# A change to a kernel

A Trainium2 kernel in raw Bass. Each change is traced through the code before it is run; then its result is given, and at the end why.

## The inputs

From the reference program:

~~~python
D_MODEL = 1024
BATCH = 1
SEQ = 256
DEPTH = 1
CHUNK = 64
Q_BLOCK = 128
SB_HEADS = 8
SB_HEAD_DIM = 64
SB_WIDTH = SB_HEADS * SB_HEAD_DIM
RW_HEADS = 8
RW_HEAD_DIM = 64
RW_WIDTH = RW_HEADS * RW_HEAD_DIM
W_LORA = 64
A_LORA = 64
G_LORA = 128
GN_EPS = RW_HEAD_DIM * 1e-5
N_BRANCH = 2
SB_COLS = 3 * SB_WIDTH
RW_COLS = 3 * RW_WIDTH + W_LORA + A_LORA + G_LORA
GATE_COLS = N_BRANCH * D_MODEL
IN_COLS = SB_COLS + RW_COLS + GATE_COLS
D_FF = ((8 * D_MODEL + 3 * 256 - 1) // (3 * 256)) * 256
RMS_EPS = 1e-6
D_MIX = D_MODEL
POOL_WIDTH = D_MIX // 4
POOL_WINDOWS = (2, 4, 8, 16)
N_POOL_GROUPS = len(POOL_WINDOWS)
POOL_GROUP_DIM = POOL_WIDTH // N_POOL_GROUPS
SSD_WIDTH = D_MIX - POOL_WIDTH
SSD_HEAD_DIM = 64
SSD_HEADS = SSD_WIDTH // SSD_HEAD_DIM
SSD_GROUPS = 4
SSD_HEADS_PER_GROUP = SSD_HEADS // SSD_GROUPS
SSD_STATE = 128
SSD_CONV = 4
SSD_CHUNK = 128
SSD_CONV_DIM = SSD_WIDTH + 2 * SSD_GROUPS * SSD_STATE
N_EXPERT_GROUPS = 4
EXPERTS_PER_GROUP = 8
TOP_K = 2
def setup_inputs(seed=0):
    out = dict(first_inputs(seed))
    for name, value in second_inputs(seed + 1).items():
        if name != "x":
            out[name + "_2"] = value
    return out
def setup_inputs(seed=0):
    import zlib
    import numpy as np
    out = dict(_drawn_inputs(seed))
    spreads = {}
    factors = {'lnx_b': 3.911, 'conv_b_2': 3.17, 'b_group_2': 8.0, 'b_router_2': 4.998, 'd_skip_2': 3.068}
    for name, (base, spread) in spreads.items():
        noise = np.random.default_rng([zlib.crc32(name.encode()), seed]).standard_normal(out[name].shape)
        drawn = base * np.exp(spread * noise) if base else spread * noise
        out[name] = __import__('jax').numpy.asarray(drawn.astype(out[name].dtype))
    for name, factor in factors.items():
        out[name] = (out[name] * factor).astype(out[name].dtype)
    return out
~~~

## The kernel

This version passes the check below. Parts that the changes do not touch are left out, as marked.

~~~python
import numpy as np
import concourse.bass as bass
from concourse import mybir
from contextlib import ExitStack
F32 = mybir.dt.float32
F32R = mybir.dt.float32r
U8 = mybir.dt.uint8
I32 = mybir.dt.int32
ALU = mybir.AluOpType
ACT = mybir.ActivationFunctionType
AX = mybir.AxisListType
P = 128
# ... lines 13 to 15 left out
KD = D // P
# ... lines 17 to 241 left out
        w, first, last = width[name]
# ... lines 243 to 252 left out
def build(nc, A, out):
    BANK = plan_banks()
    ctx = ExitStack()
    with ctx:
        sems = {}
        def S(name):
            if name not in sems:
                sems[name] = ctx.enter_context(nc.semaphore(name))
            return sems[name]
# ... lines 262 to 380 left out
        for c, last in enumerate((("qk", 1), ("qk", 3), ("v", 1))):
# ... lines 382 to 392 left out
        stream("sb_out", [(0, cols(A["w_sb_out"][0], 0, D))], ("sem", "sb_used", 1))
# ... lines 394 to 401 left out
        for c in range(n_down):
            stream(("down", c), [(0, cols(A["w_ffn_down"][0][DOWN_K[c] * P:DOWN_K[c + 1] * P, :], 0, D))],
                   ("dn", 1, 1) if c == n_down - 1 else ("sem", "down_used", c + 1))
# ... lines 405 to 414 left out
        for n, (key, parts, last) in enumerate(W):
# ... lines 416 to 433 left out
            parts = [p for q, p, _ in W if q == key][0]
            return SLOTS[key][0], sum(src.shape[1] * src.shape[2] for _, src in parts)
        def high_of(n):
            return (hi_rw if n < N_RW else hi)[n % 3]
        def parts_view(key, pattern, **dims):
            n = split_at[key]
            r, words = split_words(n)
            return [x.rearrange(pattern, **dims) for x in (high_of(n)[:, 0:words], ring_lo[:, r, 0:words])]
        def low_part(eng, n, c0, c1):
            r, _ = split_words(n)
            return eng.tensor_tensor(ring_lo[:, r, c0:c1], ring[:, r, c0:c1], high_of(n)[:, c0:c1].bitcast(F32), ALU.subtract)
        def consumed(eng, last):
            if last[0] == "sem":
                eng.wait_ge(S(last[1]), last[2])
            else:
                filled(eng, last)
        WHOLE_NORM = {0: 1, 1: 2, 2: 3, 6: 4}
        EP = EXPERTS // 2
        LEADING = 4
        w13_full = [S(f"w13_full{c}") for c in range(KD // 2)]
        w2_full = [[S(f"w2_full{q}{c}") for c in range(KE // 2)] for q in range(2)]
        base = ring[:, :, :].rearrange("p r w -> p (r w)")
        w13s = [[x.rearrange("p (k c) -> p k c", k=4) for x in two]
                for two in ([base[:, n * SLOT:(n + 1) * SLOT] for n in range(2)], [B(f"ew13_{n}") for n in range(2)])]
        w2s = [[[base[:, 2 * SLOT + c * SLOT // 2:2 * SLOT + (c + 1) * SLOT // 2] for c in range(2)], [B(f"ew2_{4 + c}") for c in range(2)]],
               [[B(f"ew2_{2 * x + c}") for c in range(2)] for x in range(2)]]
        w2s = [[[c.rearrange("p (k c) -> p k c", k=2) for c in x] for x in q] for q in w2s]
        w13_d = A["w13_2"][0].rearrange("e (p k) c -> p e k c", p=P)
        w2_d = A["w2_2"][0].rearrange("e (p k) c -> p e k c", p=P)
        x_tok = A["x"][0].rearrange("(i p) d -> p i d", p=P)
        out_tok = out[0].rearrange("(i p) d -> p i d", p=P)
        block = ctx.enter_context(nc.Block())
        @block.sync
        def _(sp):
            sp.dma_start(xres[:, :, :], x_tok).then_inc(S("x_in"), 16)
            def parameters(t):
                a = 0
                for name, r in PAR[t]:
                    src = A[name].rearrange("x y z -> (x y z)") if len(A[name].shape) == 3 else \
                        A[name].rearrange("x y -> (x y)")
                    sp.dma_start(parrow[a:a + r, t, :], src.rearrange("(r c) -> r c", c=P)).then_inc(S(f"par_in{t}"), 16)
                    a += r
            parameters(0)
            sp.dma_start(con[:, 0:P], A["consts"][:, 0:P]).then_inc(S("ident_in"), 16)
            freed_by = {}
            def bcast(dst, src, n):
                return sp.dma_start(dst, src.partition_broadcast(P)).then_inc(S(n), 16)
            for n, (key, parts, last) in enumerate(W):
                r = n % RING
                if n == 2:
                    sp.dma_start(con[:, P:NCONST], A["consts"][:, P:NCONST]).then_inc(S("con_in"), 16)
                    for t in range(1, NPAR):
                        parameters(t)
                if n == 3:
                    sp.dma_start(wua[0:64, :], A["w_up"][0]).then_inc(S("small_in"), 16)
                    sp.dma_start(wua[64:128, :], A["a_up"][0]).then_inc(S("small_in"), 16)
                    sp.dma_start(gup[:, :], A["g_up"][0]).then_inc(S("small_in"), 16)
                    sp.dma_start(B("lvlf"), A["levels"]).then_inc(S("lvl_in"), 16)
                if key == ("ada", 0):
                    bcast(g1, A["b_ada_2"][0, 2 * D:3 * D], "gate_in")
                    bcast(g2, A["b_ada_2"][0, 5 * D:6 * D], "gate_in")
                    sp.dma_start(b_perm, A["b_ada_2"][0, 3 * D:5 * D].rearrange("(s p k) -> p s k", s=2, k=KD)
                                 ).then_inc(S("gate_in"), 16)
                if key == ("ada", 3):
                    bcast(dtb, A["dt_bias_2"][0], "router_in")
                    sp.dma_start(wgr[:, :, 0:EG], A["w_group_2"][0].rearrange("(p k) c -> p k c", p=P)).then_inc(S("router_in"), 16)
                    sp.dma_start(wgr[:, :, EG:36], A["w_router_2"][0].rearrange("(p k) c -> p k c", p=P)).then_inc(S("router_in"), 16)
                    bcast(rbias[:, 0:EG], A["b_group_2"][0], "router_in")
                    bcast(rbias[:, EG:36], A["b_router_2"][0], "par2_in")
                    bcast(alog, A["a_log_2"][0], "par2_in")
                    bcast(dsk, A["d_skip_2"][0], "par2_in")
                if r in freed_by:
                    consumed(sp, freed_by[r])
                for c0, src in parts:
                    k, w = src.shape[1], src.shape[2]
                    dst = ring[:, r, c0:c0 + k * w].rearrange("p (k c) -> p k c", k=k)
                    sp.dma_start(dst, src).then_inc(slot_full[r], 16)
                freed_by[r] = last
            def load_w13(p, c, x):
                e = p * 2 + x
# ... lines 514 to 519 stand in the diff
                             w2_d[:, bass.ds(e, 1), 2 * c:2 * c + 2, :].rearrange("p e k c -> p (e k) c")
                             ).then_inc(w2_full[q][c], 16)
            sp.wait_ge(S("gms"), NT)
            drained(sp, ("pm",))
            for x in (1, 0):
                if x == 0:
                    for c in range(KE // 2):
                        for y in range(2):
# ... lines 528 to 534 stand in the diff
            def next_w13(p):
                for c in range(KD // 2):
# ... lines 537 to 551 stand in the diff
                    next_w13(it * 2 + (LEADING + 1 + q))
                    next_w2(it * 2 + (LEADING + q), q, it * 4 + 2 * (LEADING + q))
            for i in range(NT):
                for n in range(2):
                    if (i, n) != (1, 1):
                        sp.wait_ge(S("y_out"), 2 * i + n + 1)
                        sp.dma_start(out_tok[:, i, n * 512:(n + 1) * 512], xres[:, i, n * 512:(n + 1) * 512]).then_inc(S("stored"), 16)
            sp.wait_ge(S("stored"), 16 * 2 * NT)
        @block.tensor
        def _(pe):
            mm = nc.tensor.matmul
            ident = K("ident")
            def keep_busy(ps, n):
                for _ in range(n):
                    mm(ps[:, 0:512], ident, con[:, 0:512], start=True, stop=True)
            def norm_transposes(s):
                for kk in range(4):
                    ps = write(pe, ("hT", s, kk))
                    if kk == 0:
                        keep_busy(ps, (0, 7)[s])
                    for k2 in range(2):
                        for i in range(NT):
                            if kk == 0 and k2 == 0:
                                pe.wait_ge(S("xn"), 2 * s + i + 1)
                            k = 2 * kk + k2
                            last = nc.tensor.transpose(ps[:, (k2 * NT + i) * P:(k2 * NT + i + 1) * P],
                                                       xn[s][:, i, k * P:(k + 1) * P], ident)
                    last.then_inc(*full(("hT", s, kk)))
            def normed(s, k):
                if k % 2 == 0:
                    drained(pe, ("hT", s, k // 2))
            def feature_major(key, wkey, m0, m_in_slot, first=None):
                ps = write(pe, key)
                w = slot_view(wkey, KD)
                for j in range(2):
                    for k in range(KD):
                        if first is not None and j == 0:
                            normed(first, k)
                        c = (m_in_slot + j) * P
                        last = mm(ps[:, j * SEQ:(j + 1) * SEQ], w[:, k, c:c + P], hT[:, k, :],
                                  start=(k == 0), stop=(k == KD - 1))
                last.then_inc(*full(key))
            def token_major(key, wkey, i, lhs, nk=KD):
                ps = write(pe, key)
                w = slot_view(wkey, nk)
                for k in range(nk):
                    last = mm(ps[:, 0:512], lhs[k][:, i * P:(i + 1) * P], w[:, k, 0:512],
                              start=(k == 0), stop=(k == nk - 1))
                last.then_inc(*full(key))
            def halved(key):
                n = split_at[key]
                if n < BY_TWO:
                    pe.wait_ge(S("low"), n + 1)
                else:
                    pe.wait_ge(S("in2_low"), 2 * (n - BY_TWO) + 2)
            def by_parts(ps, a, b, start, stop):
                mm(ps, a[0], b[0], start=start, stop=False)
                mm(ps, a[0], b[1], start=False, stop=False)
                return mm(ps, a[1], b[0], start=False, stop=stop)
            def token_major_by_parts(key, wkey, i, high, low, ready):
                ps = write(pe, key)
                w = parts_view(wkey, "p (k c) -> p k c", k=KD)
                for k in range(KD):
                    ready(k)
                    last = by_parts(ps[:, 0:512], [x(k)[:, i * P:(i + 1) * P] for x in (high, low)], [x[:, k, :] for x in w],
                                    k == 0, k == KD - 1)
                last.then_inc(*full(key))
            def feature_major_by_parts(key, wkey, m_in_slot, x_hi, x_lo):
                ps = write(pe, key)
                w = parts_view(wkey, "p (k c) -> p k c", k=KD)
                for h in range(2):
                    c = (m_in_slot + h) * P
                    for k in range(KD):
                        last = by_parts(ps[:, h * SEQ:(h + 1) * SEQ], [x[:, k, c:c + P] for x in w], (x_hi[:, k, :], x_lo[:, k, :]),
                                        k == 0, k == KD - 1)
                last.then_inc(*full(key))
            pe.wait_ge(S("ident_in"), 16)
            def to_columns(t):
                rows = sum(r for _, r in PAR[t])
                pe.wait_ge(S(f"par_in{t}"), 16 * len(PAR[t]))
# ... lines 632 to 654 left out
            def spread(name, sem):
                pe.wait_ge(S(sem), 1)
# ... lines 657 to 1111 left out
            ada_chunk(8)
            for i in range(NT):
                pe.wait_ge(S("ys"), i + 1)
                for a in range(2):
                    transposes(("mt", i, a), [(c, ys[:, i, (4 * a + c) * P:(4 * a + c + 1) * P])
                                              for c in range(4 if a == 0 else 2)])
                if i == 0:
                    ada_sum(8)
                    drained(pe, ("pm",))
                else:
                    ada_chunk(9)
                for a in range(2):
                    drained(pe, ("mt", i, a))
                for n in range(2):
                    arrived(pe, ("out2", n))
                    token_major(("mx", i, n), ("out2", n), i, [mixT[:, k, :] for k in range(KD)])
                    if (i, n) == (1, 0):
                        ada_sum(9)
            def last_transposes(i):
                for c in range(4):
                    ps = write(pe, ("x5", i, c))
                    if c == 0:
                        pe.wait_ge(S("xn"), 6 + i + 1)
                    for k2 in range(2):
                        k = 2 * c + k2
                        last = nc.tensor.transpose(ps[:, k2 * P:(k2 + 1) * P], xn[3][:, i, k * P:(k + 1) * P], ident)
                    last.then_inc(*full(("x5", i, c)))
            last_transposes(0)
            pe.wait_ge(S("router_in"), 16 * 4)
            logits = write(pe, ("rt",))
            for i in range(NT):
                for k in range(KD):
                    if k % 2 == 0:
                        drained(pe, ("x5", i, k // 2))
                    last = mm(logits[:, i * 64:i * 64 + 36], hT[:, k, i * P:(i + 1) * P], wgr[:, k, :], start=(k == 0),
                              stop=(k == KD - 1))
                if i == 0:
                    keep_busy(write(pe, ("x5", 1, 0)), 2)
                    last_transposes(1)
            last.then_inc(*full(("rt",)))
            ps = write(pe, ("rk",))
            keep_busy(ps, 5)
            pe.wait_ge(S("chosen"), 1)
            sel = rtb[4][:, 0:NT * EXPERTS].rearrange("p (i c) -> p i c", i=NT)
            for n, terms in enumerate(((("strict", 0),), (("ones", 0), ("strict", 1)), (("ones", 0), ("ones", 1)))):
                for j, (name, i) in enumerate(terms):
                    last = mm(ps[:, n * EXPERTS:(n + 1) * EXPERTS], K(name), sel[:, i, :], start=(j == 0),
                              stop=(j == len(terms) - 1))
            last.then_inc(*full(("rk",)))
            spare_bank = (BANK["rk",][0] + 1) % 8
            pe.wait_ge(bank_free[spare_bank], max(t for bb, t in BANK.values() if bb == spare_bank) + 1)
            keep_busy(bank[spare_bank], 2)
            for b in range(8):
                uses = max(t for bb, t in BANK.values() if bb == b) + 1
                pe.wait_ge(bank_free[b], uses)
            def clear_sums():
                pe.wait_ge(S("zero"), 1)
                for b in range(4):
                    mm(bank[b][:, 0:512], rs[0:1, 0:1].to_broadcast([1, P]), gtmp[0:1, 0:512], start=True, stop=False,
                       skip_group_check=True)
            def residual_sums():
                pe.wait_ge(S("x_new"), 6)
                for i in range(NT):
                    for n in range(2):
                        mm(bank[2 * i + n][:, 0:512], ident, xres[:, i, n * 512:(n + 1) * 512], start=True, stop=False,
                           skip_group_check=True)
            def gather(half, b0):
                for k in range(4 * half, 4 * half + 4):
                    b = bank[b0 + (k % 4) // 2]
                    for i in range(NT):
                        for x in (x_hi, x_lo):
                            last = mm(b[:, (k % 2) * SEQ:(k % 2 + 1) * SEQ], x[:, i, k * P:(k + 1) * P], one[:, i, :],
                                      start=(i == 0 and x is x_hi), stop=(i == NT - 1 and x is x_lo))
                    if k % 2:
                        last.then_inc(S("gathered"), 1)
            def both(b, x):
                return bank[b][x * CAP:(x + 1) * CAP, 0:512]
            def hidden(p, q, quads):
                pe.wait_ge(S("hg"), quads * 4)
                if not isinstance(p, int) or p > 0:
# ... lines 1192 to 1203 stand in the diff
                for f in range(KE):
                    last = nc.tensor.transpose(bank[6][:, f * P:(f + 1) * P], ac[:, 0, f * P:(f + 1) * P], ident)
                last.then_inc(S("turns"), 1)
            def turn_weights(q, quads):
                pe.wait_ge(S("onew"), quads)
                for i in range(NT):
                    last = nc.tensor.transpose(bank[7][:, i * P:(i + 1) * P], onew[:, i, q, :], ident)
                last.then_inc(S("w_turns"), 1)
            def expert_out(p, q, turn):
                pe.wait_ge(S("ac_turned"), p + 1)
                for c in range(KE // 2):
                    pe.wait_ge(w2_full[q][c], turn * 32 + 32)
                    for n in range(2):
                        for f in (2 * c, 2 * c + 1):
                            for x in range(2):
                                last = mm(both(4 + n, x), acT[:, 0, f, x * CAP:(x + 1) * CAP],
                                          w2s[q][x][f // 2][:, f % 2, n * 512:(n + 1) * 512], start=(f == 0), stop=(f == KE - 1))
                        if c == KE // 2 - 1 and n == 0:
                            last.then_inc(S("y_first"), 1)
                    last.then_inc(S("w2_used"), 1)
            def combine(p):
                pe.wait_ge(S("y_low"), p * 2 + 2)
                pe.wait_ge(S("w_turned"), p + 1)
                for i in range(NT):
                    for n in range(2):
                        for y in (y_hi[n], y_lo[:, n, :]):
                            last = mm(bank[2 * i + n][:, 0:512], oneT[:, i * P:(i + 1) * P], y, start=False, stop=False,
                                      skip_group_check=True)
                    if isinstance(p, int) and p == EP - 1:
                        last.then_inc(S("summed"), 1)
            pe.wait_ge(S("x_split"), NT)
            pe.wait_ge(S("one"), 1)
            gather(0, 4)
            gather(1, 6)
            pe.wait_ge(S("crowded"), 1)
            many = pe.value_load(crowded[0:1, 0:1])
            with pe.If(many < 1):
                hidden(0, 0, 1)
                residual_sums()
                turn_ac(0)
                turn_weights(0, 1)
                expert_out(0, 0, 0)
                with pe.Fori(0, EP // 2 - 1) as it:
                    p = it * 2 + 1
                    hidden(p, 1, it + 1)
                    pe.wait_ge(S("one"), it + 2)
                    pe.wait_ge(S("y_slots"), p * 2)
                    gather(0, 4)
                    turn_ac(p)
                    combine(p - 1)
                    pe.wait_ge(S("hg"), it * 4 + 6)
                    gather(1, 4)
                    turn_weights(1, it + 1)
                    pe.wait_ge(S("hg"), it * 4 + 8)
                    expert_out(p, 1, it)
                    p = it * 2 + 2
                    hidden(p, 0, it + 2)
                    combine(p - 1)
                    turn_ac(p)
                    turn_weights(0, it + 2)
                    expert_out(p, 0, it + 1)
                hidden(EP - 1, 1, EP // 2)
                combine(EP - 2)
                turn_ac(EP - 1)
                turn_weights(1, EP // 2)
                expert_out(EP - 1, 1, EP // 2 - 1)
                keep_busy(bank[6], 3)
                combine(EP - 1)
            with pe.Else():
                clear_sums()
                with pe.Fori(0, EP // 2) as two:
# ... lines 1275 to 1281 stand in the diff
                                    for k in range(KD):
                                        last = mm(bank[4 + 2 * i + half][:, 0:512], hT[:, k, i * P:(i + 1) * P],
                                                  w13s[x][k // 4][:, k % 4, half * EF:(half + 1) * EF], start=(k == 0), stop=(k == KD - 1))
                                    last.then_inc(S("hidden"), 1)
                            for i in range(NT):
                                pe.wait_ge(S("act_out"), it * 4 + (2 * x + i + 1))
                                for f in range(KE):
                                    last = nc.tensor.transpose(bank[4 + 2 * i][:, f * P:(f + 1) * P],
                                                               ac[:, i, f * P:(f + 1) * P], ident)
                                last.then_inc(S("turns"), 1)
                            for c in range(KE // 2):
                                pe.wait_ge(w2_full[q][c], two * 32 + 32)
                            for i in range(NT):
                                pe.wait_ge(S("turned"), it * 4 + (2 * x + i + 1))
                                for n in range(2):
                                    for f in range(KE):
# ... lines 1298 to 1305 stand in the diff
            def bcast(dst, src, n):
                return act.dma_start(dst, src.partition_broadcast(P)).then_inc(S(n), 16)
            squares = [0]
            def next_square():
                if squares[0]:
                    act.wait_ge(S("sq"), squares[0])
                squares[0] += 1
            def pre_norm(n, ready, dump):
                for i in range(NT):
                    ready(i)
                    next_square()
                    A_(dump, xres[:, i, :], ACT.Square, accum_out=ss[n][:, i:i + 1]).then_inc(S("sq"), 1)
            def root(n):
                act.wait_ge(S("ms"), WHOLE_NORM[n])
                A_(sd[n][:, 0:NT], ms[n][:, 0:NT], ACT.Sqrt).then_inc(S("sd"), 1)
            def load_root(n):
                act.wait_ge(S("sd"), 1)
                A_(spare[:, n:n + 1], sd[0][:, 0:1], ACT.Sqrt)
            def transposed(s, scale, bias):
                for kk in (0, 2):
                    ps = filled(act, ("hT", s, kk))
                    for k2 in range(2):
                        k = 2 * kk + k2
                        kw = {"bias": bias(k)} if bias else {}
                        ins = A_(hT[:, k, :], ps[:, k2 * SEQ:(k2 + 1) * SEQ], ACT.Identity, scale=scale(k), **kw)
                    ins.then_inc(*free(("hT", s, kk)))
            def post_norm(n, name):
                for j in range(4):
                    half, i = (j // 2, j % 2) if name == "mo" else (j % 2, j // 2)
                    ps = filled(act, (name, i, half))
                    next_square()
                    A_(junk[:, 0:512], ps[:, :], ACT.Square, accum_out=ss[n][:, 2 * i + half:2 * i + half + 1]
                       ).then_inc(S("sq"), 1)
                root(n)
            def high_half(n, a):
                if a == 0:
                    arrived(act, SPLIT[n][0])
                    if n >= 3:
                        consumed(act, SPLIT[n - 3][1])
                r, words = split_words(n)
                f = slice(a * words // 2, (a + 1) * words // 2)
                A_(high_of(n)[:, f], ring[:, r, f], ACT.Copy).then_inc(S("high"), 1)
            def high_parts(n):
                for a in range(2):
                    high_half(n, a)
            def transposed_high(s, scale, bias):
                for kk in range(4):
                    ps = filled(act, ("hT", s, kk))
                    for k2 in range(2):
                        k = 2 * kk + k2
                        kw = {"bias": bias(k)} if bias else {}
                        ins = A_(hT_hi[s][:, k, :], ps[:, k2 * SEQ:(k2 + 1) * SEQ], ACT.Identity, scale=scale(k), **kw)
                    ins.then_inc(S("h_high"), 1)
            pre_norm(0, lambda i: act.wait_ge(S("x_in"), 16), junk)
            root(0)
            drained(act, ("par", 0))
            transposed(0, lambda k: par("norm_mix_pre", k), None)
            for kk in range(4):
                drained(act, ("hT", 0, kk))
            A_(hT_hi[0][:, :, :], hT[:, :, :], ACT.Copy).then_inc(S("h0_high"), 1)
            high_parts(0)
            act.wait_ge(S("omu"), 1)
            def shifted(m):
                if m < 4:
                    return rT[:, m, :]
                if m < 8:
                    return kT[:, m - 4, :]
                return vT[:, m - 8, :] if m < 12 else lora[:, m - 12, :]
            for j in RW_ORDER:
                ps = filled(act, ("rw", j))
                for h in range(2):
                    ins = A_(shifted(2 * j + h), ps[:, h * SEQ:(h + 1) * SEQ], ACT.Identity, scale=omu[:, 2 * j + h:2 * j + h + 1])
                ins.then_inc(S("rw_own"), 1)
                if j == 6:
                    high_parts(1)
                    for t in range(1, NPAR):
                        drained(act, ("par", t))
                    drained(act, ("rw", 6))
                    A_(lora[0:64, 0, :], lora[0:64, 0, :], ACT.Tanh).then_inc(S("lora"), 1)
                    A_(lora[:, 1, :], lora[:, 1, :], ACT.Sigmoid).then_inc(S("lora"), 1)
# ... lines 1386 to 1663 left out
            with act.If(many < 1):
# ... lines 1665 to 1671 left out
                def silu(p):
                    act.wait_ge(S("w13_used"), p * 4 + 4)
# ... lines 1674 to 1688 left out
                with act.Fori(0, EP // 2 - 1) as it:
# ... lines 1690 to 1697 left out
            with act.Else():
                with act.Fori(0, EP) as it:
# ... lines 1700 to 1749 left out
        def _(dve):
# ... lines 1751 to 2299 left out
            def of_quad(buf, t):
                return buf[:, bass.ds(t * 8, 8)].unsqueeze(2).to_broadcast([P, 4 * NT, CAP])
# ... lines 2302 to 2331 left out
            with dve.If(many < 1):
# ... lines 2333 to 2336 left out
                def weigh(t):
                    dve.wait_ge(S("one"), t + 1)
                    if not isinstance(t, int) or t > 0:
# ... lines 2340 to 2376 left out
                with dve.Fori(0, EP // 2 - 2) as it:
# ... lines 2378 to 2393 left out
            with dve.Else():
                with dve.Fori(0, EP) as it:
                    for x in range(2):
                        for i in range(NT):
                            dve.wait_ge(S("sa"), it * 4 + (2 * x + i + 1))
                            V.scalar_tensor_tensor(by_row(ac[:, i, :]), in_rows(sa[:, i, :]), gate[:, i, bass.ds(it * 2 + x, 1)],
# ... lines 2400 to 2445 left out
~~~

## The check

Each version is built for the chip and then run in the instruction-level simulator with its race detector on. The run must end, and the outputs must be finite and agree with the reference within bounds. A version can fail by a data race, a semaphore race, a deadlock, NaN or inf, wrong values, a read of memory that it has not written, or a refusal by the build. The simulator fills memory that was never written with NaN and refuses most reads of bytes that still belong to an earlier tile.

## Change 1, to the kernel above

~~~diff
--- before.py
+++ after.py
@@ -514,6 +514,10 @@
                 sp.dma_start(w13s[x][c // 2][:, 2 * (c % 2):2 * (c % 2) + 2, :],
                              w13_d[:, bass.ds(e, 1), 2 * c:2 * c + 2, :].rearrange("p e k c -> p (e k) c")
                              ).then_inc(w13_full[c], 16)
+            def load_row(p, k, x, sem):
+                e = p * 2 + x
+                sp.dma_start(w13s[x][0][:, k:k + 1, :],
+                             w13_d[:, bass.ds(e, 1), k:k + 1, :].rearrange("p e k c -> p (e k) c")).then_inc(sem, 16)
             def load_w2(p, q, c, x):
                 e = p * 2 + x
                 sp.dma_start(w2s[q][x][c],
@@ -528,7 +532,9 @@
                             load_w2(1, 1, c, y)
                     for r in range(RING):
                         filled(sp, freed_by[r])
-                for c in range(KD // 2):
+                for k in range(2):
+                    load_row(0, k, x, w13_full[0])
+                for c in range(1, KD // 2):
                     load_w13(0, c, x)
                 for c in range(KE // 2):
                     load_w2(0, 0, c, x)
@@ -537,15 +543,28 @@
                     sp.wait_ge(S("w13_used"), p * 4 + (c + 1))
                     for x in range(2):
                         load_w13(p + 1, c, x)
+            def second_w13():
+                for k in range(2):
+                    sp.wait_ge(*((S("first_row"), 1) if k == 0 else (S("w13_used"), 1)))
+                    for x in range(2):
+                        load_row(1, k, x, w13_full[0] if k else S("row_in"))
+                for c in range(1, KD // 2):
+                    sp.wait_ge(S("w13_used"), c + 1)
+                    for x in range(2):
+                        load_w13(1, c, x)
             def next_w2(p, q, used):
                 for c in range(KE // 2):
                     sp.wait_ge(S("w2_used"), used + (c + 1))
                     for x in range(2):
                         load_w2(p + 2, q, c, x)
-            with sp.Fori(0, LEADING // 2) as it:
+            second_w13()
+            next_w2(0, 0, 0)
+            next_w13(1)
+            next_w2(1, 1, 2)
+            with sp.Fori(0, LEADING // 2 - 1) as it:
                 for q in range(2):
-                    next_w13(it * 2 + q)
-                    next_w2(it * 2 + q, q, it * 4 + 2 * q)
+                    next_w13(it * 2 + (2 + q))
+                    next_w2(it * 2 + (2 + q), q, it * 4 + (4 + 2 * q))
             next_w13(LEADING)
             with sp.Fori(0, EP // 2 - 1 - LEADING // 2) as it:
                 for q in range(2):
@@ -1192,12 +1211,16 @@
                     pe.wait_ge(S("ac_turned"), p)
                     pe.wait_ge(S("w_turned"), p)
                 for c in range(KD // 2):
-                    pe.wait_ge(w13_full[c], p * 32 + 32)
+                    if c == 0 and (not isinstance(p, int) or p > 0):
+                        pe.wait_ge(S("row_in"), 32)
+                    pe.wait_ge(w13_full[c], p * 32 + (64 if c == 0 else 32))
                     for k in (2 * c, 2 * c + 1):
                         for half in range(2):
                             for x in range(2):
                                 last = mm(both(6 + half, x), hg[:, k, (2 * q + x) * CAP:(2 * q + x + 1) * CAP],
                                           w13s[x][k // 4][:, k % 4, half * EF:(half + 1) * EF], start=(k == 0), stop=(k == KD - 1))
+                        if isinstance(p, int) and p == 0 and k == 0:
+                            last.then_inc(S("first_row"), 1)
                     last.then_inc(S("w13_used"), 1)
             def turn_ac(p):
                 pe.wait_ge(S("ac"), p + 1)
@@ -1275,7 +1298,7 @@
                     for q in range(2):
                         it = two * 2 + q
                         for c in range(KD // 2):
-                            pe.wait_ge(w13_full[c], it * 32 + 32)
+                            pe.wait_ge(w13_full[c], it * 32 + (64 if c == 0 else 32))
                         for x in range(2):
                             for i in range(NT):
                                 for half in range(2):
@@ -1298,8 +1321,11 @@
                                         last = mm(bank[2 * i + n][:, 0:512], acT[:, i, f, :],
                                                   w2s[q][x][f // 2][:, f % 2, n * 512:(n + 1) * 512],
                                                   start=False, stop=False, skip_group_check=True)
+                                    if x == 1 and i == 0 and n == 0:
+                                        last.then_inc(S("first_row"), 1)
                                 if x == 1:
                                     last.then_inc(*((S("w13_used"), 4) if i == 0 else (S("w2_used"), 2)))
+                        pe.wait_ge(S("row_in"), 32)
         @block.scalar
         def _(act):
             A_ = nc.scalar.activation
~~~

### Trace

1. The diff, hunk by hunk.
 - `load_row(p, k, x, sem)` is new: one k row of `w13s[x][0]` (k = 0 or 1), incrementing a chosen semaphore by 16.
 - The first pair's chunk c=0 becomes two row loads per x on `w13_full[0]`; c=1..3 stay `load_w13`.
 - `second_w13()` is new: pair 1's rows 0 and 1 separately, then c=1..3. New semaphores `first_row` and `row_in`.
 - The first two trips of the leading SP loop are unrolled; the loop now makes `LEADING // 2 - 1` trips.
 - `hidden` waits `row_in` for p > 0, adds 32 to the c=0 threshold, and increments `first_row` after k=0 of p=0.
 - Else branch: the same threshold, `first_row` on one output matmul, and a `row_in` wait at the end of each q.

2. Operands of `load_row`. The destination `w13s[x][0][:, k:k + 1, :]` is one row of a view with 4 rows. The source `w13_d[:, bass.ds(e, 1), k:k + 1, :]` becomes [P, 1, c] after the rearrange. `load_w13` for c=0 writes `2 * (c % 2):2 * (c % 2) + 2` = rows 0:2 of the same buffer from k 0:2, so two row loads cover exactly those bytes. Partitions stay in dim 0 and the last dim is contiguous. The queue is SP, a plain copy. Legal.

3. Counts for pair 0. The outer `for x in (1, 0)` runs `for k in range(2): load_row(0, k, x, w13_full[0])`: 4 DMAs, 64 in all. PE waits `p * 32 + (64 if c == 0 else 32)` = 64 at p=0. Could a partial sum of four in-flight DMAs meet it? The Trainium skill's DMA page warns that DMAs sharing a semaphore can fill each other's count. Here 64 is the full total, and no further increment to `w13_full[0]` is issued until `w13_used` reaches 1, which a matmul behind that wait raises. So all four have landed. For c=1..3, 2 × 16 = 32 against a wait of 32.

4. Counts for pair 1. Row 0 gives `row_in` 2 × 16 = 32; row 1 gives `w13_full[0]` 64 + 32 = 96. PE waits `row_in` 32 and 1·32 + 64 = 96. Pair 2 comes from `next_w13(1)`, whose `load_w13(2, 0, x)` adds 32: 128, against 2·32 + 64 = 128. A middle pair, p=8: 64 + 8·32 = 320, and the wait is 320. The last, p=15 if EP is 16: 544 and 544. Other chunks: 32 per pair, wait p·32 + 32, unchanged.

5. May row 0 be overwritten early? SP waits `first_row` 1. In the If branch this is attached to `last` after the half and x loops at k=0, so to the fourth matmul of k=0. The Trainium skill's TensorE page says matmuls start and end in program order and a single increment on the last one is sound, so the reads of row 0 for both x and both halves are done. The matmuls then running read row 1 or later, disjoint bytes. Row 1 waits `w13_used` 1, attached after k=1. Chunks c=1..3 wait `c + 1` = 2, 3, 4, each after that chunk's reads. The write-after-read order holds.

6. Two increments on one instruction? `first_row` sits on the last matmul of k=0; `w13_used` sits on the last matmul of k=1, since `last` is reassigned in the k loop. In the Else branch `first_row` sits on n=0's last f, and `w13_used` on n=1's last f. Different instructions in both.

7. Is row 0 of pair 1 covered when it is read? In the If branch `hidden(p, 1, it + 1)` has a non-int p, so `pe.wait_ge(S("row_in"), 32)` precedes k=0. Later calls find it met: `row_in` stays at 32, and `w13_full[0]` guards their whole chunk. In the Else branch there is no such wait at the top of the trip, but the trip for it=0 ends with `pe.wait_ge(S("row_in"), 32)`, indented inside `for q` and after the x loop. The reads of it=1 follow it in PE order, after a wait of 96 as well. Covered.

8. Does that closing wait deadlock? SP's row-0 loads need `first_row` 1, which PE raises at x=1, i=0, n=0 of it=0, before the closing wait. SP's earlier work consists of the initial loads, which PE's first waits need anyway. Then `w13_used` jumps by 4 at i=0, satisfying 1 through 4, and `w2_used` by 2 at i=1, satisfying `next_w2(0, 0, 0)`. PE needs only the row-0 loads to leave the wait. No cycle. In the If branch SP waits `first_row`, then `w13_used` 1..4, all raised within `hidden(0, ...)`, which needs only pair 0.

9. Is overwriting row 0 safe in the Else branch? `first_row` comes from an output matmul after the hidden matmuls of both x for this trip, so all `w13s` reads precede it on PE. This is later than in the If branch, but correct.

10. Semaphore race on `first_row` in the Else branch: it rises once per trip. Could a second increment run unordered with SP's wait for 1? The second trip starts only after PE's `row_in` wait for 32, those increments come from DMAs SP issued after its `first_row` wait, so the second increment is ordered behind the wait. `row_in` receives no increment after 32. This closes.

11. The unrolled SP sequence. Before: `next_w13` and `next_w2` for p=0..3, with used values 0, 2, 4, 6. Now `second_w13` stands for p=0; then `next_w2(0, 0, 0)`, `next_w13(1)`, `next_w2(1, 1, 2)`; then one trip at it=0 with p = 2, 3 and `4 + 2 * q` = 4, 6. `next_w13(LEADING)` = 4 follows unchanged. No pair is skipped or repeated, and `w2_full` totals are untouched. Integer arguments to `bass.ds` already occur in `load_w13(0, c, x)` and `load_w2(1, 1, c, y)`.

12. The remaining places. First writes into ring and `ew13` bytes keep their guards: x=1 after `gms` and `drained(sp, ("pm",))`, x=0 after `filled(sp, freed_by[r])`. `w13_used` rises by 4 per pair as before, which ACT's `p * 4 + 4` needs. PSUM targets are unchanged. Two more semaphores are taken; the total cannot be formed because many names are left out. Whether a left-out line also waits on `w13_full[0]` is not visible.

13. Weighing. No printed line fails. The riskiest access is the DMA of pair 1's row 0 while PE still works in the same buffer; it is closed by `last.then_inc(S("first_row"), 1)` at k=0 and on the reading side by `pe.wait_ge(S("row_in"), 32)` in both branches. The counts agree at the first, middle and last pair. The residual risk is the semaphore total and unseen waits. The forecast is that the version passes.

Verdict before the run: it passes the check (chance of passing: 90 in 100).

### Result

The version passed the check. It also gave the right result on a Trainium2 chip.

## Why change 1 passed

A near version failed with a semaphore race:

~~~text
SemaphoreRace: PE (I-4991) waits for semaphore $119 w13_full0 >= 96, which can be met by SP (I-252) (incremented it to 80), SP (I-253) (incremented it to 96) and also by SP (I-255) (incremented it to 112), SP (I-256) (incremented it to 128): on hardware the wait may pass after either.
~~~

From that version to this one:

~~~diff
--- before.py
+++ after.py
@@ -515,8 +515,8 @@
                              w13_d[:, bass.ds(e, 1), 2 * c:2 * c + 2, :].rearrange("p e k c -> p (e k) c")
                              ).then_inc(w13_full[c], 16)
-            def load_row(p, k, x):
+            def load_row(p, k, x, sem):
                 e = p * 2 + x
                 sp.dma_start(w13s[x][0][:, k:k + 1, :],
-                             w13_d[:, bass.ds(e, 1), k:k + 1, :].rearrange("p e k c -> p (e k) c")).then_inc(w13_full[0], 16)
+                             w13_d[:, bass.ds(e, 1), k:k + 1, :].rearrange("p e k c -> p (e k) c")).then_inc(sem, 16)
             def load_w2(p, q, c, x):
                 e = p * 2 + x
@@ -534,5 +534,5 @@
                         filled(sp, freed_by[r])
                 for k in range(2):
-                    load_row(0, k, x)
+                    load_row(0, k, x, w13_full[0])
                 for c in range(1, KD // 2):
                     load_w13(0, c, x)
@@ -548,5 +548,5 @@
                     sp.wait_ge(*((S("first_row"), 1) if k == 0 else (S("w13_used"), 1)))
                     for x in range(2):
-                        load_row(1, k, x)
+                        load_row(1, k, x, w13_full[0] if k else S("row_in"))
                 for c in range(1, KD // 2):
                     sp.wait_ge(S("w13_used"), c + 1)
@@ -1212,4 +1212,6 @@
                     pe.wait_ge(S("w_turned"), p)
                 for c in range(KD // 2):
+                    if c == 0 and (not isinstance(p, int) or p > 0):
+                        pe.wait_ge(S("row_in"), 32)
                     pe.wait_ge(w13_full[c], p * 32 + (64 if c == 0 else 32))
                     for k in (2 * c, 2 * c + 1):
@@ -1324,4 +1326,5 @@
                                 if x == 1:
                                     last.then_inc(*((S("w13_used"), 4) if i == 0 else (S("w2_used"), 2)))
+                        pe.wait_ge(S("row_in"), 32)
         @block.scalar
         def _(act):
~~~

Pair 1's row 0 is reloaded into `w13s[x][0]` while PE still works through pair 0, so its two DMAs and row 1's two can be in flight together before PE waits for pair 1.

In the near version all four raised `w13_full[0]`. Pair 0 left it at 64, so pair 1 took it through 80, 96, 112 and 128, while PE waited for `p * 32 + (64 if c == 0 else 32)`, 96 at p = 1. The message names exactly these: SP I-252 and I-253 (80, 96), which fit row 0, and I-255 and I-256 (112, 128), which fit row 1. Any mix worth 32 opens the wait, so PE could read a row that had not landed. The Trainium skill's DMA page states the rule: engines finish independently, and DMAs sharing a semaphore can fill each other's count.

Here `load_row(1, k, x, w13_full[0] if k else S("row_in"))` splits the counts. Row 0 brings `row_in` to 32 and row 1 brings `w13_full[0]` to 96, each the full total at its wait. `pe.wait_ge(S("row_in"), 32)` guards the read in `hidden` and closes each trip of the other branch. Overwriting row 0 is safe because SP waits for `first_row`, raised in `hidden` by the matmul that makes that row's last read and in the other branch by a later output matmul.

The trace in hindsight. The forecast was right. Steps 3, 4 and 7 decided it: pair 0 totals 64, pair 1 brings `row_in` to 32 and `w13_full[0]` to 96, and both waits ask for the full total. Step 3 cited the shared-semaphore warning for pair 0; step 4 counted the split that keeps pair 1 clear of it, without asking what one semaphore would have done. Step 5 closed the overwrite of row 0 correctly, and step 10 the repeated `first_row`. Step 1 is false in one detail: it says that the first two trips of the leading SP loop are unrolled, but with `LEADING = 4` that loop made two trips and only the first, p = 0 and 1, is unrolled, as step 11 counts. The slip did not affect the forecast. Step 12 left the semaphore total and unseen waits on `w13_full[0]` open; the passing run and the right result on the chip settle the total for this version, and the unseen waits for the branch that was run.

To carry over. To what the semaphore already holds, when one load is split into pieces issued at different times, add every increment that can be in flight at the consumer's wait and is not ordered after the increments that the wait counts; if the threshold is less than that total, wait for the total, or give the early piece its own semaphore and wait on it in every branch that reads the data.
